# Two-layer network: attention and gated state-space branches, then squared-ReLU MLP

A Trainium2 kernel in Tile, and a series of changes to it. Each change is traced through the code, then its result is given.

The kernel builds a table of numbered steps and emits them in order, `SLOTS` = 370 per layer; a step can load a weight half, split it, run a slot of matmuls, or run follow-up work. Weights and activations are split into a float32r high part and a remainder, and TensorE sums three products of these parts in PSUM banks with tags `acc`, `yav` and `tmp`. ScalarE evacuates banks and evaluates functions, VectorE does arithmetic, GpSimd takes some remainders, and the sync queue loads weights. Tiles of a tag share `bufs` slots, and `res` keeps certain TensorE steps from landing on the same number. Dependencies between accesses of a tile, taken in emission order, become semaphore waits, except between two TensorE instructions, which get queue order only.

## The inputs

The reference program's inputs, by name, type and shape:

~~~text
x: float32 [1, 256, 1024]
positions: int32 [1, 256]
ln1_g: float32 [2, 1024]
ln1_b: float32 [2, 1024]
w_in: float32 [2, 1024, 11296]
conv_w: float32 [2, 4, 4096]
conv_b: float32 [2, 4096]
dt_bias: float32 [2, 32]
a_log: float32 [2, 32]
d_skip: float32 [2, 32]
ssm_norm_w: float32 [2, 2048]
w_attn_proj: float32 [2, 1024, 1024]
w_ssm_proj: float32 [2, 2048, 1024]
w_out: float32 [2, 1024, 1024]
ln2_g: float32 [2, 1024]
ln2_b: float32 [2, 1024]
w_up: float32 [2, 1024, 4096]
w_down: float32 [2, 4096, 1024]
~~~

## The kernel

This version passes the check below. Parts that the changes do not touch are left out, as marked.

~~~python
import math
from collections import defaultdict
from contextlib import ExitStack
import numpy as np
import concourse.bass as bass
import concourse.tile as tile
from concourse import mybir
from concourse._compat import with_exitstack
F32 = mybir.dt.float32
F32R = mybir.dt.float32r
I32 = mybir.dt.int32
AF = mybir.ActivationFunctionType
OP = mybir.AluOpType
D = 1024
S = 256
DEPTH = 2
ALPHA = float(np.float32((2 * DEPTH) ** 0.25))
EPS = 1e-5
NEG = -1.0e30
KD = D // 128
CHUNK = 512
NP = 32 * 5 + 16 + 16
HALVES = 185
HALF = 1024
KF = 32
SLOTS = 370
LATE = 79
U_BUFS = 31
Y_BUFS = 4
LOAD_AHEAD = 8
LOW_AHEAD = 4
START = -10
WARM = 10
SS0, SS_STRIDE = 72, 6.75
SS_AT = tuple(int(SS0 + SS_STRIDE * (2 * g + 1)) + 6 for g in range(8))
AT_S = (98, 111, 118, 125, 132, 138, 145, 152)
AT_V = (111, 125, 132, 138, 145, 152, 159, 165)
def _bcast_rows(ap, offset, n):
    return bass.AP(tensor=ap.tensor, offset=ap.offset + offset, ap=[[0, 128], [1, n]])
def _two_pi_pieces(n, bits):
    rest = 2.0 * math.pi
    out = []
    for _ in range(n):
# ... lines 44 to 49 left out
        rest -= p
    return out
@with_exitstack
def trunk(ctx: ExitStack, tc: tile.TileContext, x, xT, pos, w, pch, hp, lnp, out):
    nc = tc.nc
    PSUM = bass.MemoryType.PSUM
    consts = ctx.enter_context(tc.tile_pool(name="consts", bufs=1))
    sb = ctx.enter_context(tc.tile_pool(name="sb", bufs=1))
    ps = ctx.enter_context(tc.tile_pool(name="ps", bufs=1, space=PSUM))
    dram = ctx.enter_context(tc.tile_pool(name="dram", bufs=1, space=bass.MemoryType.DRAM))
# ... lines 60 to 65 left out
    W = {}
    def at(s, fn, *a, **k):
        steps[int(s)].append(lambda: fn(*a, **k))
    busy = set()
    def res(s):
        s = int(s)
        while s in busy:
            s += 1
        busy.add(s)
        return s
    def u_tile(name, dt=F32, shape=(128, 2, CHUNK)):
        return sb.tile(list(shape), dt, name=name, tag="u", bufs=U_BUFS)
    def new_acc(name):
        return ps.tile([128, CHUNK], F32, name=name, tag="acc", bufs=4)
    def new_yav(name):
        return ps.tile([128, CHUNK], F32, name=name, tag="yav", bufs=2)
    def new_tmp(name):
        return ps.tile([128, CHUNK], F32, name=name, tag="tmp", bufs=2)
    raws = {}
    HALVED = ((0, 0), (0, 1), (0, 2))
    def pieces(key, only=None):
        if key not in HALVED:
            return (slice(0, HALF),)
        both = (slice(0, 512), slice(512, HALF))
        return both if only is None else both[only:only + 1]
    def aside(h):
        return 5 <= h < 37 and h % 2
    def load_half(key, only=None):
        L, h = key
        if key not in raws:
            raws[key] = u_tile(f"raw{L}_{h}", shape=(128, HALF))
        for c in (slice(0, HALF),) if only is None else pieces(key, only):
            nc.sync.dma_start(out=raws[key][:, c], in_=w[L * HALVES + h, :, c])
    def high_half(key, only=None):
        L, h = key
        if key not in W:
            W[key] = u_tile(f"whi{L}_{h}", F32R, (128, HALF))
        for c in pieces(key, only):
            nc.scalar.copy(out=W[key][:, c], in_=raws[key][:, c])
    def low_half(key):
        L, h = key
        lo = u_tile(f"wlo{L}_{h}", F32R, (128, HALF))
        raw = raws.pop(key)
        for c in pieces(key):
            eng = nc.gpsimd if aside(h) else nc.vector
            eng.tensor_tensor(out=lo[:, c], in0=raw[:, c], in1=W[key][:, c].bitcast(F32), op=OP.subtract)
        W[key] = (W[key], lo)
    def need(L, h, s, early=None):
        low = s - LOW_AHEAD if early is None else early
        lows[low].append((L, h))
        highs[low - 2].append((L, h))
        loads[low - 2 - LOAD_AHEAD].append((L, h))
    def mm3(o, xh, xl, wh, wl, first, last):
        nc.tensor.matmul(o, xh, wh, start=first, stop=False)
        nc.tensor.matmul(o, xh, wl, start=False, stop=False)
        nc.tensor.matmul(o, xl, wh, start=False, stop=last)
    def cols(base, L, h0, src, alloc, nk=KD, outer_from=None, quiet=False):
        g = {}
        outer_from = nk if outer_from is None else outer_from
        def slot(pairs):
            if "o" not in g:
                g["o"] = alloc()
            for low in range(2):
                for t, k in pairs:
                    wt, c = W[L, h0 + k // 2][low], (k % 2) * CHUNK
                    xh, xl, kk = src(k)
                    for j, x in enumerate((xh, xl)[:2 - low]):
                        nc.tensor.matmul(g["o"][t], x[:, kk, t * 128:t * 128 + 128], wt[:, c:c + CHUNK],
                                         start=(k == 0 and not low and not j), stop=(k == nk - 1 and low == 1))
        s = base
        for k in range(0, outer_from):
            if k % 2 == 0:
                need(L, h0 + k // 2, s)
            slots[s] = (slot, [(0, k), (1, k)])
            s += 1
        for t in range(2):
            for k in range(outer_from, nk, 2):
                if t == 0:
                    need(L, h0 + k // 2, s, base - 12 + k if quiet else None)
                slots[s] = (slot, [(t, k), (t, k + 1)])
                s += 1
        return g
    def acc_pair(name):
        def f():
            f.tile = [new_acc(name + "a"), new_acc(name + "b")]
            return f.tile
        return f
    def yav_pair(name):
        def f():
            f.tile = [new_yav(name + "a"), new_yav(name + "b")]
            return f.tile
        return f
    def rows(base, L, h0, k0, accs, src, outer=False):
        def one(t, n, k):
            wh, wl = W[L, h0 + k - k0]
            xh, xl, kk = src(k)
            mm3(accs()[n, t], xh[:, kk, t * 128:t * 128 + 128], xl[:, kk, t * 128:t * 128 + 128],
                wh[:, n * CHUNK:n * CHUNK + CHUNK], wl[:, n * CHUNK:n * CHUNK + CHUNK], k == 0, k == KF - 1)
        def slot(todo):
            for a in todo:
                one(*a)
# ... lines 167 to 180 left out
    ident = consts.tile([128, 128], F32, name="ident")
# ... lines 182 to 184 left out
    cmask = consts.tile([128, 384], F32, name="cmask")
    amask = consts.tile([128, 256], F32, name="amask")
    mhalf = consts.tile([128, 8], F32, name="mhalf")
    ones = consts.tile([128, 128], F32R, name="ones")
# ... lines 189 to 202 left out
    x_tok = consts.tile([128, 2, D], F32, name="x_tok")
    def new_x(name):
        both = sb.tile([128, KD, 2, S], F32R, name=name, tag="xhl", bufs=1)
        return both[:, :, 0, :], both[:, :, 1, :], both
    X = {}
    X[0] = new_x("x0")
    xraw = {}
    def load_x(j):
        a, n = ((0, 1), (1, 1), (2, 2), (4, 2), (6, 2))[j]
        t = u_tile(f"xraw{j}", shape=(128, n, S))
        nc.sync.dma_start(out=t, in_=xT[:, a:a + n, :])
        xraw[a] = t
    def split_x(k, n):
        src = xraw[k]
        hi, lo = (X[0][i][:, k:k + n, :] for i in range(2))
        nc.scalar.copy(out=hi, in_=src)
        nc.vector.tensor_tensor(out=lo, in0=src, in1=hi.bitcast(F32), op=OP.subtract)
    def load_x_tok():
        nc.sync.dma_start(out=x_tok, in_=x.rearrange("(t p) d -> p t d", p=128))
    cos2 = consts.tile([128, 2, 16], F32, name="cos2")
    sin2 = consts.tile([128, 2, 16], F32, name="sin2")
    R = {}
    def rope_load():
        R["posi"] = consts.tile([128, 2], I32, name="posi")
        nc.gpsimd.dma_start(out=R["posi"], in_=pos)
        R["invf"] = consts.tile([128, 8], F32, name="invf")
        for j in range(8):
            nc.gpsimd.memset(R["invf"][:, j:j + 1], float(np.float32(500000.0 ** (-2.0 * j / 16.0))))
        for n in ("ang", "nrev"):
            R[n] = consts.tile([128, 2, 8], F32, name=n)
    def rope_angles():
        posf = consts.tile([128, 2], F32, name="posf")
# ... lines 235 to 241 left out
        nc.vector.tensor_scalar(out=nrev, in0=nrev, scalar1=MAGIC, scalar2=None, op0=OP.subtract)
    def rope_reduce(a, b):
        ang, nrev = R["ang"], R["nrev"]
        for p in _two_pi_pieces(8, 6)[a:b]:
            nc.vector.scalar_tensor_tensor(out=ang, in0=nrev, scalar=-p, in1=ang, op0=OP.mult, op1=OP.add)
    def rope_sin():
        ang = R["ang"]
        nc.vector.tensor_scalar(out=ang, in0=ang, scalar1=3.1415925, scalar2=-3.1415925, op0=OP.min, op1=OP.max)
        nc.scalar.activation(sin2[:, :, 8:16], ang, AF.Sin)
    def rope_cos():
        ang, nrev = R["ang"], R["nrev"]
        nc.vector.tensor_scalar(out=sin2[:, :, 0:8], in0=sin2[:, :, 8:16], scalar1=-1.0, scalar2=None, op0=OP.mult)
        nc.vector.scalar_tensor_tensor(out=nrev, in0=ang, scalar=-1.0, in1=ang, op0=OP.mult, op1=OP.min)
        nc.vector.tensor_scalar(out=nrev, in0=nrev, scalar1=math.pi / 2, scalar2=None, op0=OP.add)
        for h in range(2):
            nc.scalar.activation(cos2[:, :, 8 * h:8 * h + 8], nrev, AF.Sin)
    def split_psum(s, hi, lo, src):
        nc.scalar.copy(out=hi, in_=src)
        if s is None:
            nc.vector.tensor_tensor(out=lo, in0=src, in1=hi.bitcast(F32), op=OP.subtract)
            return
        at(s, lambda: nc.vector.tensor_tensor(out=lo, in0=src, in1=hi.bitcast(F32), op=OP.subtract))
    def new_T(name):
        return (u_tile(name + "h", F32R, (128, 4, S)), u_tile(name + "l", F32R, (128, 4, S)))
    def transpose_half(s, dst, src, t, j, name):
        tp = new_tmp(name).rearrange("p (k s) -> p k s", k=4)
        for k in range(4):
            nc.tensor.transpose(tp[:, k, :], src[:, k * 128:k * 128 + 128], ident)
        split_psum(s, dst[0][:, j:j + 4, t * 128:t * 128 + 128], dst[1][:, j:j + 4, t * 128:t * 128 + 128], tp)
    def transpose_pair(src, c, name):
        tp = new_tmp(name).rearrange("p (k s) -> p k s", k=2)
        for k in range(2):
            for t in range(2):
                nc.tensor.transpose(tp[:, k, t * 128:t * 128 + 128],
                                    src[:, t, c + k * 128:c + k * 128 + 128], ident)
        return tp
    def rstd_of(dst, src, n):
        nc.gpsimd.tensor_tensor(out=dst, in0=src, in1=mhalf[:, 0:n], op=OP.pow)
    class Norm:
        def __init__(self, name, mix, gb, xn):
            self.name, self.mix, self.gb, self.xn = name, mix, gb, xn
            self.st, self.mv = {}, {}
        def part(self, t, n, bn=True):
            if n == 0:
                self.st[t] = sb.tile([128, 2, 6], F32, name=f"{self.name}st{t}", tag="st", bufs=3)
                self.mv[t] = sb.tile([128, 5], F32, name=f"{self.name}mv{t}", tag="mv", bufs=3)
# ... lines 288 to 292 left out
        def bn(self, t, n):
            nc.vector.bn_stats(out=self.st[t][:, n, :], in_=x_tok[:, t, n * CHUNK:n * CHUNK + CHUNK])
        def stats(self, t):
            mv = self.mv[t]
            nc.vector.bn_aggr(out=mv[:, 0:2], in_=self.st[t])
            nc.vector.tensor_scalar(out=mv[:, 2:3], in0=mv[:, 1:2], scalar1=EPS, scalar2=None, op0=OP.add)
            rstd_of(mv[:, 3:4], mv[:, 2:3], 1)
# ... lines 300 to 316 left out
        def centre(self, t, n):
            xs = x_tok[:, t, n * CHUNK:n * CHUNK + CHUNK]
            nc.vector.scalar_tensor_tensor(out=xs, in0=xs, scalar=self.mv[t][:, 0:1], in1=self.gb()[n][:, 0, :],
                                           op0=OP.subtract, op1=OP.mult)
        def last(self, t, n, eng):
            xs = x_tok[:, t, n * CHUNK:n * CHUNK + CHUNK]
            nc.vector.scalar_tensor_tensor(out=xs, in0=xs, scalar=self.mv[t][:, 3:4], in1=self.gb()[n][:, 1, :],
                                           op0=OP.mult, op1=OP.add)
            eng.dma_start(out=out[t * 128:t * 128 + 128, n * CHUNK:n * CHUNK + CHUNK], in_=xs)
        def turn(self, t, n):
            transpose_half(None, X[self.xn], x_tok[:, t, n * CHUNK:n * CHUNK + CHUNK], t, 4 * n,
                           f"{self.name}x{t}{n}")
    def load_ln(dst, L, which):
        for n in range(2):
            g = u_tile(f"ln{L}{which}{n}")
            for j in range(2):
                nc.gpsimd.dma_start(out=g[:, j, :], in_=_bcast_rows(
                    lnp, ((L * 2 + which) * 2 + j) * D + n * CHUNK, CHUNK))
            dst.append(g)
    def plan_layer(L):
        B = L * SLOTS
        P = {}
        def load_params():
            P["pc"] = sb.tile([128, NP], F32, name=f"pc{L}", tag="pc", bufs=2)
            nc.gpsimd.dma_start(out=P["pc"], in_=pch[L])
            P["hp"] = sb.tile([128, 2, 32], F32, name=f"hpt{L}", tag="hpt", bufs=2)
            nc.gpsimd.dma_start(out=P["hp"], in_=bass.AP(tensor=hp.tensor, offset=hp.offset + L * 64,
                                                         ap=[[0, 128], [32, 2], [1, 32]]))
        at(B - 40 if L else 1, load_params)
        busy.update(B + v + i for v in AT_S for i in range(2))
        xsrc = lambda k: (X[2 * L][0], X[2 * L][1], k)
        def gemm_ct(o, h, half):
            wh, wl = W[L, h]
            for i in range(4):
                k, c = 4 * half + i, (4 * half + i) * 128
                xh, xl, kk = xsrc(k)
                a, b = wh[:, c:c + 128], wl[:, c:c + 128]
                nc.tensor.matmul(o, a, xh[:, kk, :], start=(k == 0), stop=False)
                nc.tensor.matmul(o, a, xl[:, kk, :], start=False, stop=False)
                nc.tensor.matmul(o, b, xh[:, kk, :], start=False, stop=(k == KD - 1))
        def gemm_ct2(o, h, half, src, k0=None, nh=1):
            wh, wl = W[L, h]
            k0 = 4 * half if k0 is None else k0
            end = k0 + 4 == 8 * nh
            def both():
                for i in range(4):
                    x2, kk = src(k0 + i)
                    nc.tensor.matmul(o, wh[:, (4 * half + i) * 128:(4 * half + i) * 128 + 128],
                                     x2[:, kk].rearrange("p j s -> p (j s)"), start=(k0 + i == 0),
                                     stop=(end and i == 3))
            def left():
                for i in range(4):
                    x2, kk = src(k0 + i)
                    nc.tensor.matmul(o[:, 0:S], wl[:, (4 * half + i) * 128:(4 * half + i) * 128 + 128],
                                     x2[:, kk, 0, :], start=False, stop=False)
            for f in (left, both) if k0 % 8 == 4 else (both, left):
                f()
        def take_right(out, o):
            nc.scalar.copy(out=out, in_=o[:, S:2 * S])
        def add_left(out, o, to=None):
            nc.vector.tensor_tensor(out=out if to is None else to, in0=o[:, 0:S], in1=out, op=OP.add)
        def dt_slot(half):
            if half == 0:
                P["dtp"] = new_acc(f"dtp{L}")
            gemm_ct(P["dtp"][:, 0:S], 4, half)
        def dt_evac():
            P["dtc"] = sb.tile([32, S], F32, name=f"dtc{L}", tag="csT", bufs=2)
            nc.scalar.copy(out=P["dtc"], in_=P["dtp"][0:32, 0:S])
        def dt_tok():
            dtp = new_tmp(f"dtt{L}")
            for t in range(2):
                nc.tensor.transpose(dtp[:, t * 32:t * 32 + 32], P["dtc"][:, t * 128:t * 128 + 128],
                                    ident[0:32, 0:32])
            P["dtp"] = dtp
        def dt_softplus():
            hpt, dtp = P["hp"], P["dtp"]
            aneg = sb.tile([128, 32], F32, name=f"aneg{L}", tag="aneg", bufs=1)
            dt = sb.tile([128, 2, 32], F32, name=f"dt{L}", tag="dt", bufs=2)
            dw = sb.tile([128, 4, 64], F32, name=f"dw{L}", tag="dw", bufs=1)
            P["dt"] = dt
            dt2 = dt.rearrange("p t h -> p (t h)")
            nc.vector.tensor_tensor(out=dt, in0=dtp[:, 0:64].rearrange("p (t h) -> p t h", t=2),
                                    in1=hpt[:, 0, :].unsqueeze(1).to_broadcast([128, 2, 32]), op=OP.add)
            nc.vector.scalar_tensor_tensor(out=dw[:, 0, :], in0=dt2, scalar=-1.0, in1=dt2, op0=OP.mult, op1=OP.min)
# ... lines 401 to 414 left out
            adt = sb.tile([128, 2, 32], F32, name=f"adt{L}", tag="adt", bufs=1)
            P["adt"] = adt
            nc.vector.tensor_tensor(out=adt, in0=dt, in1=aneg.unsqueeze(1).to_broadcast([128, 2, 32]), op=OP.mult)
        def dt_sums():
            adt = P["adt"]
            csp = new_tmp(f"csp{L}")
            nc.tensor.matmul(csp[0:32, 0:256], adt[:, 0, :], cmask[:, 0:256], start=True, stop=False)
            nc.tensor.matmul(csp[0:32, 128:256], adt[:, 1, :], cmask[:, 0:128], start=False, stop=True)
            csT = sb.tile([32, S], F32, name=f"csT{L}", tag="csT", bufs=2)
            nc.scalar.copy(out=csT, in_=csp[0:32, 0:256])
            P["csT"] = csT
            P["csd"] = dram.tile([32, S], F32, name=f"csd{L}", tag="csd", bufs=2)
            nc.sync.dma_start(out=P["csd"], in_=csT)
        def dt_turn():
# ... lines 429 to 432 left out
            cst = sb.tile([128, 2, 32], F32, name=f"cst{L}", tag="cst", bufs=2)
            nc.vector.tensor_copy(cst.rearrange("p t h -> p (t h)"), ctp[:, 0:64])
            P["cst"] = cst
        need(L, 4, B + 8)
        for half in range(2):
            slots[B + 8 + half] = (dt_slot, half)
        at(B + 10, dt_evac)
        at(B + 13, dt_tok)
        at(B + 13, dt_softplus)
        at(B + 21, dt_sums)
        at(B + 36, dt_turn)
        busy.update(B + i for i in (13, 21, 36))
        XB = B + 10
        cacc, c4s = {}, {}
        def conv_slot(i, half):
            if half == 0:
                cacc[i] = (new_yav if i % 3 == 2 else new_acc)(f"acc_x{L}_{i}")
            gemm_ct2(cacc[i], 5 + i, half, lambda k: (X[2 * L][2], k))
        rights = {}
        def conv_right(i):
            if i % 2 == 0:
                rights[i // 2] = sb.tile([128, 2, S], F32, name=f"xr{L}_{i // 2}", tag="y", bufs=Y_BUFS)
            take_right(rights[i // 2][:, i % 2, :], cacc[i])
        def conv_left(i):
            add_left(rights[i // 2][:, i % 2, :], cacc[i], cacc[i][:, 0:S])
        def conv_taps(i, first):
            if i % 4 == 0 and first:
                c4s[i // 4] = u_tile(f"cv{L}_{i // 4}", shape=(128, 4, S))
            pc, c, o = P["pc"], c4s[i // 4][:, i % 4, :], cacc[i][:, 0:S]
            q = i * 5
            if first:
                nc.scalar.activation(c, o, AF.Identity, scale=pc[:, q + 3:q + 4], bias=pc[:, q + 4:q + 5])
                return
            for j in range(3):
                d = 3 - j
                nc.vector.scalar_tensor_tensor(out=c[:, d:S], in0=o[:, 0:S - d], scalar=pc[:, q + j:q + j + 1],
                                               in1=c[:, d:S], op0=OP.mult, op1=OP.add)
        def conv_silu(b):
            nc.scalar.activation(c4s[b], c4s[b], AF.Silu)
        xs_t, cbm = {}, {}
        def xs_turn(b, t):
            if t == 0:
                xs_t[b] = u_tile(f"xs{L}{b}")
            tp = new_tmp(f"xtp{L}{b}{t}")
            for i in range(4):
                nc.tensor.transpose(tp[:, i * 128:i * 128 + 128], c4s[b][:, i, t * 128:t * 128 + 128], ident)
            nc.scalar.copy(out=xs_t[b][:, t, :], in_=tp)
        def cb_make(g):
            c4 = c4s[4 + g // 2]
            bt, ct = c4[:, 2 * (g % 2), :], c4[:, 2 * (g % 2) + 1, :]
            cp = new_tmp(f"cbp{L}{g}")
            nc.tensor.matmul(cp[:, 0:256], bt[:, 0:128], ct, start=True, stop=True)
            nc.tensor.matmul(cp[:, 256:384], bt[:, 128:256], ct[:, 128:256], start=True, stop=True)
            cbm[g] = sb.tile([128, 384], F32, name=f"cb{L}{g}", tag="cb", bufs=8)
            nc.vector.tensor_tensor(out=cbm[g], in0=cp[:, 0:384], in1=cmask, op=OP.mult)
        for i in range(32):
            need(L, 5 + i, XB + 2 * i)
            for half in range(2):
                slots[XB + 2 * i + half] = (conv_slot, i, half)
            at(XB + 2 * i + 2, conv_right, i)
            at(XB + 2 * i + 2, conv_left, i)
            at(XB + 2 * i + 4, conv_taps, i, True)
            at(XB + 2 * i + 5, conv_taps, i, False)
        for b in range(8):
            r = XB + 8 * b + 8
            at(r + 5, conv_silu, b)
            for j in range(2):
                if b < 4:
                    at(res(r + 12 + j), xs_turn, b, j)
                else:
                    at(res(r + 12 + j), cb_make, 2 * (b - 4) + j)
        T = {}
        def qk_evac(which, c, f):
            tk = T[which + "s", c] = u_tile(f"{which}s{L}{c}")
            for t in range(2):
                nc.scalar.copy(out=tk[:, t, :], in_=f.tile[t])
        def qk_rope(which, c):
            tk = T[which + "s", c]
            rt = sb.tile([128, 2, 8, 16], F32, name=f"{which}r{L}{c}", tag="rope", bufs=1)
            t4 = tk.rearrange("p t (h d) -> p t h d", h=8)
            for o in range(2):
                nc.vector.tensor_tensor(
                    out=rt[:, :, :, 8 * o:8 * o + 8], in0=t4[:, :, :, 8 - 8 * o:16 - 8 * o],
                    in1=sin2[:, :, 8 * o:8 * o + 8].unsqueeze(2).to_broadcast([128, 2, 8, 8]), op=OP.mult)
            a = t4[:, :, :, 0:16]
            nc.vector.tensor_tensor(out=a, in0=a, in1=cos2.unsqueeze(2).to_broadcast([128, 2, 8, 16]), op=OP.mult)
            nc.vector.tensor_tensor(out=a, in0=a, in1=rt, op=OP.add)
        def qk_turn(which, c, j):
            if j == 0:
                T[which, c] = u_tile(f"{which}T{L}{c}", shape=(128, 4, S))
            tp = transpose_pair(T[which + "s", c], 256 * j, f"{which}tp{L}{c}{j}")
            eng = nc.scalar.copy if j == 0 else nc.vector.tensor_copy
            eng(out=T[which, c][:, 2 * j:2 * j + 2, :], in_=tp)
        def v_evac(c, f):
            T["v", c] = u_tile(f"v{L}{c}")
            for t in range(2):
                nc.scalar.copy(out=T["v", c][:, t, :], in_=f.tile[t])
        for c in range(2):
            for i, which in enumerate("qkv"):
                j = 3 * c + i
                base = B + 74 + 8 * (j - 1) if j else B
                f = acc_pair(f"acc_{which}{L}{c}")
                cols(base, L, 37 + 4 * (j - 1) if j else 0, xsrc, f,
                     outer_from=0 if (j == 0 and L) else None, quiet=True)
                if which == "v":
                    at(base + 8, v_evac, c, f)
                else:
                    late = LATE if (j == 0 and not L) else 0
                    at(base + 9, qk_evac, which, c, f)
                    at(base + 9 + late, qk_rope, which, c)
                    at(res(base + 12 + late), qk_turn, which, c, 0)
                    at(res(base + 13 + late), qk_turn, which, c, 1)
        def ct_bank(base, h0, c0, c1, name):
            g = {}
            def slot(c, half):
                if c == c0 and half == 0:
                    g["o"] = new_acc(f"acc_{name}{L}_{c}")
                gemm_ct(g["o"][:, (c - c0) * S:(c - c0) * S + S], h0 + c, half)
            for c in range(c0, c1):
                need(L, h0 + c, base + 2 * c)
                for half in range(2):
                    slots[base + 2 * c + half] = (slot, c, half)
            return g
        zs, ga, gs = {}, {}, {}
        def act_evac(d, b, banks, func, name):
            d[b] = u_tile(f"{name}{L}{b}", shape=(128, 4, S))
            for j in range(2):
                nc.scalar.activation(d[b][:, 2 * j:2 * j + 2, :].rearrange("p k s -> p (k s)"), banks[j]["o"], func)
        for b in range(4):
            banks = [ct_bank(B + 114, 57, 4 * b + 2 * j, 4 * b + 2 * j + 2, "z") for j in range(2)]
            at(B + 114 + 8 * b + 8, act_evac, zs, b, banks, AF.Silu, "z")
        def gate_evac(d, n, f, name):
            d[n] = u_tile(f"{name}{L}{n}")
            for t in range(2):
                nc.scalar.activation(d[n][:, t, :], f.tile[t], AF.Sigmoid)
        for d, name, base, h0 in ((ga, "ga", B + 146, 73), (gs, "gs", B + 162, 81)):
            for n in range(2):
                f = acc_pair(f"acc_{name}{L}{n}")
                cols(base + 8 * n, L, h0 + 4 * n, xsrc, f)
                at(base + 8 * n + 8, gate_evac, d, n, f, name)
        G = {}
        attT = {}
        def at_scores(p):
            sp = [new_tmp(f"sp{L}_{2 * p + i}") for i in range(2)]
            c, kk = p // 4, p % 4
            for a, b in ((0, 128), (128, 384)):
                for i in range(2):
                    qh, kh = T["q", c][64 * i:64 * i + 64, kk, :], T["k", c][64 * i:64 * i + 64, kk, :]
                    nc.tensor.matmul(sp[i][:, a:b], qh[:, a:a + 128], kh[:, 0:b - a], start=True, stop=True)
            for i in range(2):
                at_mask(2 * p + i, sp[i])
        def at_mask(h, sp):
            e = sb.tile([128, 384], F32, name=f"pe{L}_{h}", tag="e15", bufs=4)
            nm = sb.tile([128, 6], F32, name=f"nm{L}_{h}", tag="nm", bufs=3)
            for t, (a, b) in enumerate(((0, 128), (128, 384))):
                nc.vector.tensor_tensor_reduce(out=e[:, a:b], in0=sp[:, a:b], in1=amask[:, 256 + a - b:256], scale=-0.125,
                                               scalar=3.0e38, op0=OP.add, op1=OP.min, accum_out=nm[:, t:t + 1])
            G["e", h], G["nm", h] = e, nm
        def at_exp(h):
            e, nm = G["e", h], G["nm", h]
            for t, (a, b) in enumerate(((0, 128), (128, 384))):
                nc.scalar.activation(e[:, a:b], e[:, a:b], AF.Exp, scale=-1.0, bias=nm[:, t:t + 1],
                                     accum_out=nm[:, 2 + t:3 + t])
        def at_norm(h):
            e, nm = G["e", h], G.pop(("nm", h))
            nc.vector.reciprocal(out=nm[:, 4:6], in_=nm[:, 2:4])
            for t, (a, b) in enumerate(((0, 128), (128, 384))):
                nc.vector.tensor_scalar(out=e[:, a:b], in0=e[:, a:b], scalar1=nm[:, 4 + t:5 + t], scalar2=None,
                                        op0=OP.mult)
        def at_turn(h):
# ... lines 603 to 606 left out
            pt = sb.tile([128, 384], F32, name=f"pts{L}_{h}", tag="pt", bufs=2)
            nc.scalar.copy(out=pt, in_=tp[:, 0:384])
            G["pt", h] = pt
        def at_av(p):
# ... lines 611 to 614 left out
            for t, (a, b) in enumerate(((0, 256), (256, 384))):
                for i in range(2):
                    h = 2 * p + i
                    hs = slice((h % 8) * 64, (h % 8) * 64 + 64)
                    nc.tensor.matmul(av[64 * i:64 * i + 64, 128 * t:256], T["v", h // 8][:, t, hs],
                                     G["pt", h][:, a:b], start=(t == 0), stop=(t == 1))
            for i in range(2):
                G.pop(("pt", 2 * p + i))
        def at_out(s, g):
            if g % 2 == 0:
                attT[g // 2] = new_T(f"attT{L}{g // 2}")
            r = slice(2 * (g % 2), 2 * (g % 2) + 2)
            split_psum(s, attT[g // 2][0][:, r, :], attT[g // 2][1][:, r, :], G.pop(("av", g)))
        def at_pair(p):
            s = B + AT_S[p]
            at(s, at_scores, p)
            for i in range(2):
                at(s + 1 + i, at_exp, 2 * p + i)
                at(s + 2 + i, at_norm, 2 * p + i)
            v = B + AT_V[p]
            r = v - 5
            for i in range(2):
                r = res(r)
                at(r, at_turn, 2 * p + i)
                r += 1 + p // 7
            assert r < v
            at(v, at_av, p)
            if p % 2 == 1:
                at(v + 1, at_out, v + 1, p // 2)
        E = {}
        yT = {}
        def ss_load(p):
            E["pb", p] = sb.tile([128, 2, S], F32, name=f"pb{L}_{p}", tag="pb", bufs=2)
            nc.sync.dma_start(out=E["pb", p].rearrange("p i s -> p (i s)"),
                              in_=P["csd"][2 * p:2 * p + 2, :].rearrange("h s -> (h s)").partition_broadcast(128))
        def ss_seg(p):
            pb = E.pop(("pb", p))
            e = sb.tile([128, 2, 384], F32, name=f"ev{L}_{p}", tag="e3", bufs=3)
            cst = P["cst"]
            for i in range(2):
                h = 2 * p + i
                for t in range(2):
                    nc.vector.tensor_scalar(out=e[:, i, 256 * t:256 + 128 * t], in0=pb[:, i, 128 * t:256],
                                            scalar1=cst[:, t, h:h + 1], scalar2=0.0,
                                            op0=OP.subtract, op1=OP.min)
            E[p] = e
        def ss_exp(p):
            nc.scalar.activation(E[p], E[p], AF.Exp)
        def ss_mask(p):
            e, dt, cb = E[p], P["dt"], cbm[p // 2]
            for i in range(2):
                h = 2 * p + i
                for t in range(2):
                    r = slice(256 * t, 256 + 128 * t)
                    nc.vector.scalar_tensor_tensor(out=e[:, i, r], in0=e[:, i, r], scalar=dt[:, t, h:h + 1],
                                                   in1=cb[:, r], op0=OP.mult, op1=OP.mult)
        def ss_y(p):
            g = p // 2
            if p % 2 == 0:
                E["yp", g] = new_yav(f"yp{L}{g}").rearrange("p (k s) -> p k s", k=2)
            yp, e, xt = E["yp", g][:, p % 2, :], E.pop(p), xs_t[p // 4]
            for t in range(2):
                for i in range(2):
                    hs = slice((2 * (p % 4) + i) * 64, (2 * (p % 4) + i) * 64 + 64)
                    nc.tensor.matmul(yp[64 * i:64 * i + 64, 128 * t:256], xt[:, t, hs],
                                     e[:, i, 256 * t:256 + 128 * t], start=(t == 0), stop=(t == 1))
        def ss_sum(g):
            y = sb.tile([128, 2, S], F32, name=f"y{L}{g}", tag="y", bufs=Y_BUFS)
            yp = E.pop(("yp", g))
            for k in range(2):
                ct = 2 * g + k
                nc.vector.scalar_tensor_tensor(out=y[:, k, :], in0=c4s[ct // 4][:, ct % 4, :],
                                               scalar=P["pc"][:, 176 + ct:177 + ct], in1=yp[:, k, :],
                                               op0=OP.mult, op1=OP.add)
            E["y", g] = y
        def ss_gate(g):
            y = E["y", g]
            k = 2 * (g % 2)
            nc.vector.tensor_tensor(out=y, in0=y, in1=zs[g // 2][:, k:k + 2, :], op=OP.mult)
        def ss_square(g):
            E["sq", g] = sb.tile([128, 2, S], F32, name=f"sq{L}{g}", tag="sq", bufs=1)
            nc.scalar.activation(E["sq", g], E["y", g], AF.Square)
        def ss_add(g):
            sq = E["sq", g]
            nc.vector.tensor_tensor(out=sq[:, 0, :], in0=sq[:, 0, :], in1=sq[:, 1, :], op=OP.add)
        def ss_sq_high(g):
            E["sh", g] = sb.tile([128, 2, S], F32R, name=f"sh{L}{g}", tag="sh", bufs=1)
            nc.scalar.copy(out=E["sh", g][:, 0, :], in_=E["sq", g][:, 0, :])
        def ss_sq_low(g):
            sh = E["sh", g]
            nc.vector.tensor_tensor(out=sh[:, 1, :], in0=E.pop(("sq", g))[:, 0, :], in1=sh[:, 0, :].bitcast(F32),
                                    op=OP.subtract)
        def ss_mean(g):
# ... lines 708 to 711 left out
            r = sb.tile([128, S], F32, name=f"rs{L}{g}", tag="rs", bufs=1)
            rc = sb.tile([128, 8], F32, name=f"rc{L}{g}", tag="rc", bufs=2)
# ... lines 714 to 717 left out
            E["rs", g], E["rc", g] = r, rc
        def ss_rstd(g):
            nc.vector.transpose(E["rs", g].rearrange("p (b r) -> p b r", b=8),
                                E.pop(("rc", g)).unsqueeze(2).to_broadcast([128, 8, 32]))
        def ss_scale(g):
            y, r = E["y", g], E.pop(("rs", g))
            for k in range(2):
                ct = 2 * g + k
                nc.vector.scalar_tensor_tensor(out=y[:, k, :], in0=y[:, k, :],
                                               scalar=P["pc"][:, 160 + ct:161 + ct], in1=r,
                                               op0=OP.mult, op1=OP.mult)
        def ss_high(g):
            if g % 2 == 0:
                yT[g // 2] = new_T(f"yT{L}{g // 2}")
            k = 2 * (g % 2)
            nc.scalar.copy(out=yT[g // 2][0][:, k:k + 2, :], in_=E["y", g])
        def ss_low(g):
            k = 2 * (g % 2)
            hi, lo = (a[:, k:k + 2, :] for a in yT[g // 2])
            nc.vector.tensor_tensor(out=lo, in0=E.pop(("y", g)), in1=hi.bitcast(F32), op=OP.subtract)
        free = 0
        for g in range(8):
            v = B + SS_AT[g]
            for p in (2 * g, 2 * g + 1):
                s = int(B + SS0 + SS_STRIDE * p)
                at(s - 10, ss_load, p)
                at(s - 1, ss_seg, p)
                at(s + 2, ss_exp, p)
                at(s + 3, ss_mask, p)
                at(v, ss_y, p)
            at(v + 1, ss_sum, g)
            s = free = max(v + 2, B + 114 + 8 * (g // 2) + 10, free + 7)
            for i, step in ((-1, ss_gate), (1, ss_square), (2, ss_add), (3, ss_sq_high), (5, ss_sq_low)):
                at(s + i, step, g)
            s = res(s + 9)
            at(s, ss_mean, g)
            at(s + 2, ss_rstd, g)
            at(s + 2, ss_scale, g)
            at(s + 3, ss_high, g)
            at(s + 5, ss_low, g)
        for p in range(8):
            at_pair(p)
        mT, mb = {}, {}
        gb1, gb2 = [], []
        def ap_gate(n, f):
            for t in range(2):
                a = ga[n][:, t, :]
                nc.vector.tensor_tensor(out=a, in0=f.tile[t], in1=a, op=OP.mult)
        def merge(n, t, f):
            m = gs[n][:, t, :]
            nc.vector.tensor_tensor(out=m, in0=f.tile[t], in1=m, op=OP.mult)
            nc.vector.tensor_tensor(out=m, in0=m, in1=ga[n][:, t, :], op=OP.add)
        def merge_turn(n, t):
            if t == 0:
                mT[n] = new_T(f"mT{L}{n}")
            transpose_half(None, mT[n], gs[n][:, t, :], t, 0, f"mTt{L}{n}{t}")
        for n in range(2):
            f = acc_pair(f"acc_ap{L}{n}")
            cols(B + 178 + 8 * n, L, 89 + 4 * n, lambda k: (*attT[k // 4], k % 4), f)
            at(B + 178 + 8 * n + 8, ap_gate, n, f)
        for n in range(2):
# ... lines 779 to 794 left out
        def new_x_at(i):
            X[i] = new_x(f"x{i}")
# ... lines 797 to 809 left out
        M = B + 242
        hT, hr = {}, {}
        msrc = lambda k: (X[2 * L + 1][0], X[2 * L + 1][1], k)
        def up_relu(c, t, o):
            if t == 0:
                hr[c] = u_tile(f"rl{L}{c}")
            nc.scalar.activation(hr[c][:, t, :], o, AF.Relu)
        def up_square(c, t):
            r = hr[c][:, t, :]
            nc.vector.tensor_tensor(out=r, in0=r, in1=r, op=OP.mult)
        def up_turn(s, t):
            if t == 0:
                hT[0] = new_T(f"hT{L}0")
            transpose_half(s, hT[0], hr[0][:, t, :], t, 0, f"hTt{L}{t}")
# ... lines 824 to 829 left out
        ub = {}
        def up_slot(c, i, half):
            if half == 0:
                ub[c, i] = (new_tmp if i % 2 else new_yav)(f"up{L}{c}{i}")
            gemm_ct2(ub[c, i], 125 + 8 * (c - 1) + i, half, lambda k: (X[2 * L + 1][2], k))
        def up_part(c, i):
            return hr[c][:, i // 2, (i % 2) * S:(i % 2) * S + S]
        def up_right(c, i):
            if i == 0:
                hr[c] = u_tile(f"rl{L}{c}")
            take_right(up_part(c, i), ub[c, i])
        def up_left(c, i):
            add_left(up_part(c, i), ub.pop((c, i)))
        def up_relu_square(c, j):
            r = hr[c][:, j, :]
            nc.vector.scalar_tensor_tensor(out=r, in0=r, scalar=0.0, in1=r, op0=OP.max, op1=OP.mult)
        def up_high(c, j):
            if j == 0:
                hT[c] = new_T(f"hT{L}{c}")
            nc.scalar.copy(out=hT[c][0][:, 2 * j:2 * j + 2, :], in_=hr[c][:, j, :].rearrange("p (k s) -> p k s", k=2))
        def up_low(c, j):
            nc.vector.tensor_tensor(out=hT[c][1][:, 2 * j:2 * j + 2, :],
                                    in0=hr[c][:, j, :].rearrange("p (k s) -> p k s", k=2),
                                    in1=hT[c][0][:, 2 * j:2 * j + 2, :].bitcast(F32), op=OP.subtract)
# ... lines 854 to 868 left out
        def dacc():
            if not D2:
                for n in range(2):
                    for t in range(2):
                        D2[n, t] = new_acc(f"acc_d{L}{n}{t}")
            return D2
# ... lines 875 to 886 left out
        if last:
# ... lines 888 to 895 left out
            for n in range(2):
                at(e + 4, nm2.last, 1, n, (nc.sync, nc.scalar)[n])
            return
        at(e, nm2.scale, 0)
        at(e + 2, nm2.part, 1, 0, False)
        at(e + 3, nm2.turn, 0, 0)
        at(e + 3, nm2.bn, 1, 0)
# ... lines 903 to 905 left out
        at(e + 4, nm2.scale, 1)
        at(e + 7, nm2.turn, 1, 0)
        at(e + 8, nm2.turn, 1, 1)
        busy.update(e + i for i in (3, 4, 7, 8))
    at(3, late_consts)
    at(2, rope_load)
    at(7, rope_angles)
    at(8, rope_reduce, 0, 4)
    at(9, rope_reduce, 4, 8)
    at(10, rope_sin)
    at(11, rope_cos)
    at(150, load_x_tok)
    for L in range(DEPTH):
        plan_layer(L)
    def pull(d, first):
        for s in sorted(s for s in d if s < first):
            d[first] += d.pop(s)
        d[first].sort()
    for d, first in ((loads, START + 1), (highs, -3), (lows, -3)):
        pull(d, first)
    first = {id(d): d.pop(s) for d, s in ((loads, START + 1), (highs, -3), (lows, -3))}
    load_x(0)
    load_half((0, 0), 0)
# ... lines 929 to 947 left out
    for s in range(START, DEPTH * SLOTS + 10):
# ... lines 949 to 956 left out
        if s in slots:
            fn, *a = slots[s]
            fn(*a)
def _cols(m, c0, n):
    kb = m.shape[0] // 256
    a = m[:, c0:c0 + n * CHUNK].reshape(kb, 2, 128, n, CHUNK)
    return a.transpose(3, 0, 2, 1, 4).reshape(n * kb, 128, HALF)
def _rows(m):
    return m.reshape(-1, 128, D)
def _tiles(m, starts):
    out = [m[:, a:a + 128].reshape(-1, KD, 128, 128).transpose(0, 2, 1, 3).reshape(-1, 128, HALF) for a in starts]
    return np.concatenate(out)
def _layout(inputs):
    f = {k: np.asarray(v) for k, v in inputs.items()}
    halves, pch, hp, lnp = [], [], [], []
    X = 5120
# ... lines 973 to 1011 left out
def kernel(**inputs):
# ... lines 1013 to 1016 left out
    for name, a in _layout(inputs).items():
        a = np.ascontiguousarray(a)
        arrays[f"in_{name}_dram"] = a
        args.append(nc.dram_tensor(f"in_{name}_dram", a.shape, mybir.dt.from_np(a.dtype), kind="ExternalInput").ap())
    args.append(nc.dram_tensor("out_0_dram", (S, D), F32, kind="ExternalOutput").ap())
# ... lines 1022 to 1026 left out
~~~

## The check

Each version is built for the chip and then run in the instruction-level simulator with its race detector on. The run must end, and the outputs must be finite and agree with the reference within bounds. A version can fail by a data race (a PSUM bank conflict among them), a semaphore race, a deadlock, NaN or inf, wrong values, a read of memory that it has not written, or a refusal by the build. The simulator fills memory that was never written with NaN and refuses most reads of bytes that still belong to an earlier tile. Tile gives a tile its slot at its first write; tiles of one tag take their slots in the order in which the code first writes them, while other ready work may be reordered; a deadlock over slots is found when the kernel is built.

## Change 1, to the kernel above

~~~diff
--- before.py
+++ after.py
@@ -107,8 +107,7 @@
         lo = u_tile(f"wlo{L}_{h}", F32R, (128, HALF))
         raw = raws.pop(key)
         for c in pieces(key):
-            eng = nc.gpsimd if aside(h) else nc.vector
-            eng.tensor_tensor(out=lo[:, c], in0=raw[:, c], in1=W[key][:, c].bitcast(F32), op=OP.subtract)
+            nc.vector.tensor_tensor(out=lo[:, c], in0=raw[:, c], in1=W[key][:, c].bitcast(F32), op=OP.subtract)
         W[key] = (W[key], lo)
     def need(L, h, s, early=None):
         low = s - LOW_AHEAD if early is None else early
@@ -437,16 +436,16 @@
         for half in range(2):
             slots[B + 8 + half] = (dt_slot, half)
         at(B + 10, dt_evac)
-        at(B + 13, dt_tok)
-        at(B + 13, dt_softplus)
-        at(B + 21, dt_sums)
-        at(B + 36, dt_turn)
-        busy.update(B + i for i in (13, 21, 36))
+        at(B + 12, dt_tok)
+        at(B + 12, dt_softplus)
+        at(B + 17, dt_sums)
+        at(B + 27, dt_turn)
+        busy.update(B + i for i in (12, 17, 27))
         XB = B + 10
         cacc, c4s = {}, {}
         def conv_slot(i, half):
             if half == 0:
-                cacc[i] = (new_yav if i % 3 == 2 else new_acc)(f"acc_x{L}_{i}")
+                cacc[i] = new_acc(f"acc_x{L}_{i}")
             gemm_ct2(cacc[i], 5 + i, half, lambda k: (X[2 * L][2], k))
         rights = {}
         def conv_right(i):
@@ -491,16 +490,16 @@
                 slots[XB + 2 * i + half] = (conv_slot, i, half)
             at(XB + 2 * i + 2, conv_right, i)
             at(XB + 2 * i + 2, conv_left, i)
-            at(XB + 2 * i + 4, conv_taps, i, True)
-            at(XB + 2 * i + 5, conv_taps, i, False)
+            at(XB + 2 * i + 3, conv_taps, i, True)
+            at(XB + 2 * i + 3, conv_taps, i, False)
         for b in range(8):
             r = XB + 8 * b + 8
-            at(r + 5, conv_silu, b)
+            at(r + 2, conv_silu, b)
             for j in range(2):
                 if b < 4:
-                    at(res(r + 12 + j), xs_turn, b, j)
+                    at(res(r + 7 + j), xs_turn, b, j)
                 else:
-                    at(res(r + 12 + j), cb_make, 2 * (b - 4) + j)
+                    at(res(r + 5 + j), cb_make, 2 * (b - 4) + j)
         T = {}
         def qk_evac(which, c, f):
             tk = T[which + "s", c] = u_tile(f"{which}s{L}{c}")
@@ -636,7 +635,7 @@
             for i in range(2):
                 r = res(r)
                 at(r, at_turn, 2 * p + i)
-                r += 1 + p // 7
+                r += 1
             assert r < v
             at(v, at_av, p)
             if p % 2 == 1:
@@ -749,7 +748,7 @@
             s = free = max(v + 2, B + 114 + 8 * (g // 2) + 10, free + 7)
             for i, step in ((-1, ss_gate), (1, ss_square), (2, ss_add), (3, ss_sq_high), (5, ss_sq_low)):
                 at(s + i, step, g)
-            s = res(s + 9)
+            s = res(s + 8)
             at(s, ss_mean, g)
             at(s + 2, ss_rstd, g)
             at(s + 2, ss_scale, g)
@@ -909,11 +908,11 @@
         busy.update(e + i for i in (3, 4, 7, 8))
     at(3, late_consts)
     at(2, rope_load)
-    at(7, rope_angles)
-    at(8, rope_reduce, 0, 4)
-    at(9, rope_reduce, 4, 8)
-    at(10, rope_sin)
-    at(11, rope_cos)
+    at(74, rope_angles)
+    at(76, rope_reduce, 0, 4)
+    at(77, rope_reduce, 4, 8)
+    at(78, rope_sin)
+    at(79, rope_cos)
     at(150, load_x_tok)
     for L in range(DEPTH):
         plan_layer(L)
~~~

It moves every weight-remainder subtraction to the vector engine, takes all convolution accumulators from `acc`, runs the dt and convolution follow-up steps earlier, shifts some reserved steps, and computes the rotary tables later. Two things are to be checked: whether the four `acc` slots free up in time for each `conv_slot` and `acc_pair`, and whether `sin2` and `cos2` are written before the first `qk_rope` reads them.

Tag `acc` has `bufs=4`. Counting steps from `B`, the first `acc_pair` fills two slots at 0 and `qk_evac` reads them at 9; `dt_slot` fills one at 8 and `dt_evac` reads it at 10. `conv_slot` opens `cacc[i]` at 10+2i, and its last readers, both `conv_taps` calls, stand at 13+2i. Convolutions 0 to 3 open at 10, 12, 14 and 16 on the spare slot and the three just released. Convolution i+4 opens at 18+2i, five steps after convolution i is last read. The k pair at 74 follows the last reads of 28 and 29 at 69 and 71; the v pair at 82 follows those of 30 and 31 at 73 and 75.

`rope_sin` at 78 writes `sin2[:, :, 8:16]`. `rope_cos` at 79 writes `sin2[:, :, 0:8]` and both halves of `cos2`. In layer 0 `qk_rope` stands at 0+9+79 = 88 for the first q chunk and at 74+9 = 83 for the first k chunk. The earliest read is emitted four steps after the last write, so the tracked dependency makes it wait.

Verdict: it passes the check.

Result: the version passed the check.

## Change 2, to the kernel above

~~~diff
--- before.py
+++ after.py
@@ -33,6 +33,7 @@
 WARM = 10
 SS0, SS_STRIDE = 72, 6.75
 SS_AT = tuple(int(SS0 + SS_STRIDE * (2 * g + 1)) + 6 for g in range(8))
+GATES = 180
 AT_S = (98, 111, 118, 125, 132, 138, 145, 152)
 AT_V = (111, 125, 132, 138, 145, 152, 159, 165)
 def _bcast_rows(ap, offset, n):
@@ -89,7 +90,7 @@
         both = (slice(0, 512), slice(512, HALF))
         return both if only is None else both[only:only + 1]
     def aside(h):
-        return 5 <= h < 37 and h % 2
+        return (5 <= h < 37 or 57 <= h < 73) and h % 2
     def load_half(key, only=None):
         L, h = key
         if key not in raws:
@@ -477,6 +478,10 @@
             for i in range(4):
                 nc.tensor.transpose(tp[:, i * 128:i * 128 + 128], c4s[b][:, i, t * 128:t * 128 + 128], ident)
             nc.scalar.copy(out=xs_t[b][:, t, :], in_=tp)
+        def xs_dt(b, t):
+            x = xs_t[b][:, t, :].rearrange("p (h d) -> p h d", h=8)
+            nc.gpsimd.tensor_tensor(out=x, in0=x, in1=P["dt"][:, t, 8 * b:8 * b + 8].unsqueeze(2).to_broadcast(
+                [128, 8, 64]), op=OP.mult)
         def cb_make(g):
             c4 = c4s[4 + g // 2]
             bt, ct = c4[:, 2 * (g % 2), :], c4[:, 2 * (g % 2) + 1, :]
@@ -498,7 +503,9 @@
             at(r + 5, conv_silu, b)
             for j in range(2):
                 if b < 4:
-                    at(res(r + 12 + j), xs_turn, b, j)
+                    e = res(r + 12 + j)
+                    at(e, xs_turn, b, j)
+                    at(e, xs_dt, b, j)
                 else:
                     at(res(r + 12 + j), cb_make, 2 * (b - 4) + j)
         T = {}
@@ -542,34 +549,43 @@
                     at(base + 9 + late, qk_rope, which, c)
                     at(res(base + 12 + late), qk_turn, which, c, 0)
                     at(res(base + 13 + late), qk_turn, which, c, 1)
-        def ct_bank(base, h0, c0, c1, name):
-            g = {}
-            def slot(c, half):
-                if c == c0 and half == 0:
-                    g["o"] = new_acc(f"acc_{name}{L}_{c}")
-                gemm_ct(g["o"][:, (c - c0) * S:(c - c0) * S + S], h0 + c, half)
-            for c in range(c0, c1):
-                need(L, h0 + c, base + 2 * c)
-                for half in range(2):
-                    slots[base + 2 * c + half] = (slot, c, half)
-            return g
         zs, ga, gs = {}, {}, {}
-        def act_evac(d, b, banks, func, name):
-            d[b] = u_tile(f"{name}{L}{b}", shape=(128, 4, S))
-            for j in range(2):
-                nc.scalar.activation(d[b][:, 2 * j:2 * j + 2, :].rearrange("p k s -> p (k s)"), banks[j]["o"], func)
-        for b in range(4):
-            banks = [ct_bank(B + 114, 57, 4 * b + 2 * j, 4 * b + 2 * j + 2, "z") for j in range(2)]
-            at(B + 114 + 8 * b + 8, act_evac, zs, b, banks, AF.Silu, "z")
+        zb = {}
+        def z_slot(i, half):
+            if half == 0:
+                zb[i] = new_acc(f"acc_z{L}_{i}")
+            gemm_ct2(zb[i], 57 + i, half, lambda k: (X[2 * L][2], k))
+        def z_right(i):
+            if i % 4 == 0:
+                zs[i // 4] = u_tile(f"z{L}{i // 4}", shape=(128, 4, S))
+            take_right(zs[i // 4][:, i % 4, :], zb[i])
+        def z_left(i):
+            add_left(zs[i // 4][:, i % 4, :], zb.pop(i))
+        def z_silu(b, r=slice(0, 4)):
+            nc.scalar.activation(zs[b][:, r, :], zs[b][:, r, :], AF.Silu)
+        for i in range(16):
+            base = B + 114 + 2 * i
+            need(L, 57 + i, base)
+            for half in range(2):
+                slots[base + half] = (z_slot, i, half)
+            at(base + 2, z_right, i)
+            at(base + 3, z_left, i)
+            if i in (1, 3):
+                at(base + 4, z_silu, 0, slice(i - 1, i + 1))
+            elif i % 4 == 3:
+                at(base + 4, z_silu, i // 4)
         def gate_evac(d, n, f, name):
             d[n] = u_tile(f"{name}{L}{n}")
             for t in range(2):
-                nc.scalar.activation(d[n][:, t, :], f.tile[t], AF.Sigmoid)
+                nc.scalar.copy(out=d[n][:, t, :], in_=f.tile[t])
+        def gate_sigmoid(d, n):
+            nc.scalar.activation(d[n], d[n], AF.Sigmoid)
         for d, name, base, h0 in ((ga, "ga", B + 146, 73), (gs, "gs", B + 162, 81)):
             for n in range(2):
                 f = acc_pair(f"acc_{name}{L}{n}")
                 cols(base + 8 * n, L, h0 + 4 * n, xsrc, f)
                 at(base + 8 * n + 8, gate_evac, d, n, f, name)
+                at(B + GATES + n, gate_sigmoid, d, n)
         G = {}
         attT = {}
         def at_scores(p):
@@ -636,7 +652,7 @@
             for i in range(2):
                 r = res(r)
                 at(r, at_turn, 2 * p + i)
-                r += 1 + p // 7
+                r += 1
             assert r < v
             at(v, at_av, p)
             if p % 2 == 1:
@@ -746,15 +762,15 @@
                 at(s + 3, ss_mask, p)
                 at(v, ss_y, p)
             at(v + 1, ss_sum, g)
-            s = free = max(v + 2, B + 114 + 8 * (g // 2) + 10, free + 7)
+            s = free = max(v + 2, B + 114 + (4 * g + 8 if g < 2 else 8 * (g // 2) + 12), free + 7)
             for i, step in ((-1, ss_gate), (1, ss_square), (2, ss_add), (3, ss_sq_high), (5, ss_sq_low)):
                 at(s + i, step, g)
             s = res(s + 9)
             at(s, ss_mean, g)
-            at(s + 2, ss_rstd, g)
-            at(s + 2, ss_scale, g)
-            at(s + 3, ss_high, g)
-            at(s + 5, ss_low, g)
+            at(s + 3, ss_rstd, g)
+            at(s + 3, ss_scale, g)
+            at(s + 4, ss_high, g)
+            at(s + 6, ss_low, g)
         for p in range(8):
             at_pair(p)
         mT, mb = {}, {}
~~~

It scales `xs_t` by dt on gpsimd through `xs_dt`, computes the z branch with `gemm_ct2` per channel tile, postpones the gate sigmoids, and shifts the steps around `ss_gate` and `ss_rstd`. Two things are to be checked: whether every slice of `zs` has passed `z_silu` before `ss_gate` reads it, and whether each product that `ss_y` accumulates carries the dt factor exactly once.

Counting from `B`, `z_silu` runs at 120 for slices 0 and 1 of `zs[0]`, at 124 for slices 2 and 3, and at 132, 140 and 148 for `zs[1]` to `zs[3]`. The new base s is 122, 129, 136, 143, 150, 157, 167 and 181 for g = 0 to 7, and `ss_gate` stands one step before it. The reads at 121, 128, 135, 142, 149, 156, 166 and 180 all follow the matching `z_silu`, so the gate is right.

`xs_dt` multiplies `xs_t[b][:, t, :]` in place by `P["dt"][:, t, 8 * b:8 * b + 8]`, at steps 30 to 55. `ss_mask` is untouched: its `scalar=dt[:, t, h:h + 1]` multiplies `e` by the same dt, for the same source token on the partition and the same head. `ss_y` then contracts `xt[:, t, hs]` with `e`, from step 84. Each term therefore holds dt twice, once from each operand. The factor differs by source token and head, so the later group scaling cannot remove it. All accesses are ordered and finite, and the sums that `ss_y` forms carry dt squared.

Verdict: it gives wrong values.

Result: the version gave wrong values.

~~~text
output 0 (1, 256, 1024): relative error 1.760e-01 (under 2e-2 is asked for); farthest at (0, 157, 572): -0.16610825061798096 for -1.3014824390411377
~~~

## Change 3, to the kernel above

~~~diff
--- before.py
+++ after.py
@@ -33,6 +33,7 @@
 WARM = 10
 SS0, SS_STRIDE = 72, 6.75
 SS_AT = tuple(int(SS0 + SS_STRIDE * (2 * g + 1)) + 6 for g in range(8))
+GATES = 180
 AT_S = (98, 111, 118, 125, 132, 138, 145, 152)
 AT_V = (111, 125, 132, 138, 145, 152, 159, 165)
 def _bcast_rows(ap, offset, n):
@@ -89,7 +90,7 @@
         both = (slice(0, 512), slice(512, HALF))
         return both if only is None else both[only:only + 1]
     def aside(h):
-        return 5 <= h < 37 and h % 2
+        return (5 <= h < 37 or 57 <= h < 73) and h % 2
     def load_half(key, only=None):
         L, h = key
         if key not in raws:
@@ -477,6 +478,10 @@
             for i in range(4):
                 nc.tensor.transpose(tp[:, i * 128:i * 128 + 128], c4s[b][:, i, t * 128:t * 128 + 128], ident)
             nc.scalar.copy(out=xs_t[b][:, t, :], in_=tp)
+        def xs_dt(b, t):
+            x = xs_t[b][:, t, :].rearrange("p (h d) -> p h d", h=8)
+            nc.gpsimd.tensor_tensor(out=x, in0=x, in1=P["dt"][:, t, 8 * b:8 * b + 8].unsqueeze(2).to_broadcast(
+                [128, 8, 64]), op=OP.mult)
         def cb_make(g):
             c4 = c4s[4 + g // 2]
             bt, ct = c4[:, 2 * (g % 2), :], c4[:, 2 * (g % 2) + 1, :]
@@ -498,7 +503,9 @@
             at(r + 5, conv_silu, b)
             for j in range(2):
                 if b < 4:
-                    at(res(r + 12 + j), xs_turn, b, j)
+                    e = res(r + 12 + j)
+                    at(e, xs_turn, b, j)
+                    at(e, xs_dt, b, j)
                 else:
                     at(res(r + 12 + j), cb_make, 2 * (b - 4) + j)
         T = {}
@@ -542,34 +549,43 @@
                     at(base + 9 + late, qk_rope, which, c)
                     at(res(base + 12 + late), qk_turn, which, c, 0)
                     at(res(base + 13 + late), qk_turn, which, c, 1)
-        def ct_bank(base, h0, c0, c1, name):
-            g = {}
-            def slot(c, half):
-                if c == c0 and half == 0:
-                    g["o"] = new_acc(f"acc_{name}{L}_{c}")
-                gemm_ct(g["o"][:, (c - c0) * S:(c - c0) * S + S], h0 + c, half)
-            for c in range(c0, c1):
-                need(L, h0 + c, base + 2 * c)
-                for half in range(2):
-                    slots[base + 2 * c + half] = (slot, c, half)
-            return g
         zs, ga, gs = {}, {}, {}
-        def act_evac(d, b, banks, func, name):
-            d[b] = u_tile(f"{name}{L}{b}", shape=(128, 4, S))
-            for j in range(2):
-                nc.scalar.activation(d[b][:, 2 * j:2 * j + 2, :].rearrange("p k s -> p (k s)"), banks[j]["o"], func)
-        for b in range(4):
-            banks = [ct_bank(B + 114, 57, 4 * b + 2 * j, 4 * b + 2 * j + 2, "z") for j in range(2)]
-            at(B + 114 + 8 * b + 8, act_evac, zs, b, banks, AF.Silu, "z")
+        zb = {}
+        def z_slot(i, half):
+            if half == 0:
+                zb[i] = new_acc(f"acc_z{L}_{i}")
+            gemm_ct2(zb[i], 57 + i, half, lambda k: (X[2 * L][2], k))
+        def z_right(i):
+            if i % 4 == 0:
+                zs[i // 4] = u_tile(f"z{L}{i // 4}", shape=(128, 4, S))
+            take_right(zs[i // 4][:, i % 4, :], zb[i])
+        def z_left(i):
+            add_left(zs[i // 4][:, i % 4, :], zb.pop(i))
+        def z_silu(b, r=slice(0, 4)):
+            nc.scalar.activation(zs[b][:, r, :], zs[b][:, r, :], AF.Silu)
+        for i in range(16):
+            base = B + 114 + 2 * i
+            need(L, 57 + i, base)
+            for half in range(2):
+                slots[base + half] = (z_slot, i, half)
+            at(base + 2, z_right, i)
+            at(base + 3, z_left, i)
+            if i in (1, 3):
+                at(base + 4, z_silu, 0, slice(i - 1, i + 1))
+            elif i % 4 == 3:
+                at(base + 4, z_silu, i // 4)
         def gate_evac(d, n, f, name):
             d[n] = u_tile(f"{name}{L}{n}")
             for t in range(2):
-                nc.scalar.activation(d[n][:, t, :], f.tile[t], AF.Sigmoid)
+                nc.scalar.copy(out=d[n][:, t, :], in_=f.tile[t])
+        def gate_sigmoid(d, n):
+            nc.scalar.activation(d[n], d[n], AF.Sigmoid)
         for d, name, base, h0 in ((ga, "ga", B + 146, 73), (gs, "gs", B + 162, 81)):
             for n in range(2):
                 f = acc_pair(f"acc_{name}{L}{n}")
                 cols(base + 8 * n, L, h0 + 4 * n, xsrc, f)
                 at(base + 8 * n + 8, gate_evac, d, n, f, name)
+                at(B + GATES + n, gate_sigmoid, d, n)
         G = {}
         attT = {}
         def at_scores(p):
@@ -661,13 +677,9 @@
         def ss_exp(p):
             nc.scalar.activation(E[p], E[p], AF.Exp)
         def ss_mask(p):
-            e, dt, cb = E[p], P["dt"], cbm[p // 2]
-            for i in range(2):
-                h = 2 * p + i
-                for t in range(2):
-                    r = slice(256 * t, 256 + 128 * t)
-                    nc.vector.scalar_tensor_tensor(out=e[:, i, r], in0=e[:, i, r], scalar=dt[:, t, h:h + 1],
-                                                   in1=cb[:, r], op0=OP.mult, op1=OP.mult)
+            e = E[p]
+            nc.vector.tensor_tensor(out=e, in0=e, in1=cbm[p // 2].unsqueeze(1).to_broadcast([128, 2, 384]),
+                                    op=OP.mult)
         def ss_y(p):
             g = p // 2
             if p % 2 == 0:
@@ -746,15 +758,15 @@
                 at(s + 3, ss_mask, p)
                 at(v, ss_y, p)
             at(v + 1, ss_sum, g)
-            s = free = max(v + 2, B + 114 + 8 * (g // 2) + 10, free + 7)
+            s = free = max(v + 2, B + 114 + (4 * g + 8 if g < 2 else 8 * (g // 2) + 12), free + 7)
             for i, step in ((-1, ss_gate), (1, ss_square), (2, ss_add), (3, ss_sq_high), (5, ss_sq_low)):
                 at(s + i, step, g)
             s = res(s + 9)
             at(s, ss_mean, g)
-            at(s + 2, ss_rstd, g)
-            at(s + 2, ss_scale, g)
-            at(s + 3, ss_high, g)
-            at(s + 5, ss_low, g)
+            at(s + 3, ss_rstd, g)
+            at(s + 3, ss_scale, g)
+            at(s + 4, ss_high, g)
+            at(s + 6, ss_low, g)
         for p in range(8):
             at_pair(p)
         mT, mb = {}, {}
~~~

It moves the dt factor from `ss_mask` to a gpsimd scaling of `xs_t`, computes the z branch with `gemm_ct2`, and postpones the gate sigmoids and the steps from `ss_rstd` onward. Two things are to be checked: whether `xs_dt` applies to each head the dt of its own token and head before `ss_y` reads it, and whether the `Y_BUFS` slots of tag `y` suffice for the shifted steps.

`xs_turn` puts tokens on partitions and 512 channels of block b along the row. `xs_dt` views the row as 8 heads of 64 and multiplies by `P["dt"][:, t, 8 * b:8 * b + 8]`, so local head h gets dt of head 8b+h for token tile t. `ss_y` picks local head `2 * (p % 4) + i` of `xs_t[p // 4]`, which is head 2p+i. `ss_mask` now multiplies only by `cbm`, so dt enters once. Counting from `B`, dt is written at 13, `xs_dt` follows `xs_turn` within steps 30 to 55, and the first `ss_y` is at 84. The skip term in `ss_sum` reads `c4s`, which stays unscaled.

The last `rights` tile in tag `y` is read at 74. `ss_sum` opens a slot at 85, 99, 112, 126, 139, 153, 166 and 180. `ss_mean` lands at 131, 140, 147 and 154 for g = 0 to 3, so `ss_low` six steps later is at 137, 146, 153 and 160. The fifth to eighth tiles, at 139, 153, 166 and 180, each find a released slot among the four.

Verdict: it passes the check.

Result: the version passed the check.
